# A change to a kernel

A Trainium2 kernel in Tile. Each change is traced through the code before it is run; then its result is given, and at the end why.

## The inputs

From the reference program:

~~~python
D_MODEL = 2048
BATCH = 1
SEQ = 256
DEPTH = 2
GRID_W = 64
POOL_WINDOWS = (2, 4, 8, 16)
POOL_GROUPS = 4
POOL_GROUP_W = D_MODEL // 16
POOL_W = POOL_GROUPS * POOL_GROUP_W
ATT_HEAD_DIM = 128
ATT_HEADS = (D_MODEL - POOL_W) // ATT_HEAD_DIM
ATT_KV_HEADS = 4
ATT_GROUP = ATT_HEADS // ATT_KV_HEADS
Q_W = ATT_HEADS * ATT_HEAD_DIM
KV_W = ATT_KV_HEADS * ATT_HEAD_DIM
Q_BLOCK = 128
ROPE_THETA = 10000.0
AB_IN_W = POOL_W + Q_W + 2 * KV_W
AB_OUT_W = POOL_W + Q_W
MLSTM_HEADS = 8
MLSTM_HEAD_DIM = D_MODEL // MLSTM_HEADS
MLSTM_W = MLSTM_HEADS * MLSTM_HEAD_DIM
MLSTM_CHUNK = 64
C_IN_W = 4 * MLSTM_W + 4 * MLSTM_HEADS
FORGET_BIAS = 3.0
D_FF = 5632
CONV_WIDTH = 3
NORM_EPS = 1e-6
kernel_name = "hybrid_pool_gqa_mlstm_convffn_encoder"
_drawn_inputs = setup_inputs
def setup_inputs(seed: int = 0) -> dict:
    key = jax.random.key(seed)
    ks = jax.random.split(key, 20)
    n_even = (DEPTH + 1) // 2
    n_odd = DEPTH // 2
    f32 = jnp.float32
    def dense(k, shape, fan_in):
        return jax.random.normal(k, shape, f32) * (fan_in ** -0.5)
    def gain(k, shape):
        return 1.0 + 0.02 * jax.random.normal(k, shape, f32)
    x = jax.random.normal(ks[0], (BATCH, SEQ, D_MODEL), f32)
    norm_mix = gain(ks[1], (DEPTH, D_MODEL))
    norm_ffn = gain(ks[2], (DEPTH, D_MODEL))
    w_in_ab = dense(ks[3], (n_even, D_MODEL, AB_IN_W), D_MODEL)
    pool_w = dense(ks[4], (n_even, POOL_GROUPS, POOL_GROUP_W, POOL_GROUP_W), POOL_GROUP_W)
    pool_scale = gain(ks[5], (n_even, POOL_W))
    q_norm = gain(ks[6], (n_even, ATT_HEAD_DIM))
    k_norm = gain(ks[7], (n_even, ATT_HEAD_DIM))
    w_out_ab = dense(ks[8], (n_even, AB_OUT_W, D_MODEL), AB_OUT_W)
    w_in_c = dense(ks[9], (n_odd, D_MODEL, C_IN_W), D_MODEL)
    gate_base = jnp.array([0.0, FORGET_BIAS, 0.0, FORGET_BIAS], f32)[None, :, None]
    b_gate_c = (gate_base + 0.1 * jax.random.normal(ks[10], (n_odd, 4, MLSTM_HEADS), f32)).reshape(
        n_odd, 4 * MLSTM_HEADS
    )
    h_norm_c = gain(ks[11], (n_odd, MLSTM_W))
    w_out_c = dense(ks[12], (n_odd, MLSTM_W, D_MODEL), MLSTM_W)
    w_up = dense(ks[13], (DEPTH, D_MODEL, 2 * D_FF), D_MODEL)
    conv_w = dense(ks[14], (DEPTH, CONV_WIDTH, 2 * D_FF), CONV_WIDTH)
    conv_b = 0.02 * jax.random.normal(ks[15], (DEPTH, 2 * D_FF), f32)
    w_down = dense(ks[16], (DEPTH, D_FF, D_MODEL), D_FF)
    return {
        "x": x,
        "norm_mix": norm_mix,
        "norm_ffn": norm_ffn,
        "w_in_ab": w_in_ab,
        "pool_w": pool_w,
        "pool_scale": pool_scale,
        "q_norm": q_norm,
        "k_norm": k_norm,
        "w_out_ab": w_out_ab,
        "w_in_c": w_in_c,
        "b_gate_c": b_gate_c,
        "h_norm_c": h_norm_c,
        "w_out_c": w_out_c,
        "w_up": w_up,
        "conv_w": conv_w,
        "conv_b": conv_b,
        "w_down": w_down,
    }
def setup_inputs(seed=0):
    import zlib
    import numpy as np
    out = dict(_drawn_inputs(seed))
    spreads = {}
    factors = {'pool_scale': 4.151,
     'q_norm': 8.0,
     'k_norm': 8.0,
     'h_norm_c': 23.05,
     'norm_ffn': 3.138,
     'conv_b': 3.208}
    for name, (base, spread) in spreads.items():
        noise = np.random.default_rng([zlib.crc32(name.encode()), seed]).standard_normal(out[name].shape)
        drawn = base * np.exp(spread * noise) if base else spread * noise
        out[name] = jnp.asarray(drawn.astype(out[name].dtype))
    for name, factor in factors.items():
        out[name] = (out[name] * factor).astype(out[name].dtype)
    return out
~~~

## The kernel

This version passes the check below. Parts that the changes do not touch are left out, as marked.

~~~python
from contextlib import ExitStack
import numpy as np
import concourse.bass as bass
import concourse.tile as tile
from concourse import mybir
from concourse._compat import with_exitstack
F32 = mybir.dt.float32
F32R = mybir.dt.float32r
AF = mybir.ActivationFunctionType
ALU = mybir.AluOpType
AX = mybir.AxisListType
PSUM = bass.MemoryType.PSUM
P = 128
D = 2048
S = 256
KT = D // P
GRID_W = 64
THETA = 10000.0
EPS = 1e-6
HD = 128
HEADS = 12
KVH = 4
GROUP = HEADS // KVH
WINDOWS = (2, 4, 8, 16)
MH = 8
MD = 256
DFF = 5632
FT = DFF // P
FCH = [4, 8, 8, 8, 8, 8]
CH = 8
NEG = -1.0e30
NGATE = 96 + 8
WARM = 5
ATT_PARTS = [[4 + h for h in range(8)], [0, 1, 2, 3], [4 + h for h in range(8, 12)]]
ML_PARTS = [list(range(12)), list(range(12, 16))]
NG = 4 * KT
NB = D // 512
C_ID = 0
C_ONE = C_ID + P
C_CONV = C_ONE + P
C_PSC = C_CONV + 2 * 88 * 4
C_HN = C_PSC + 4
NC_ALL = C_HN + 16
A_QN = 0
A_COS = A_QN + 512
A_PW = A_COS + 512
A_INV = A_PW + 512
NC_ATT = A_INV + 1024
M_MSK = 0
M_BG = M_MSK + 512
NC_ML = M_BG + 1
class Stream:
    def __init__(self, tc, wpool, spool, srcs, load_ahead, split_ahead):
        self.tc, self.nc, self.wpool, self.spool, self.srcs = tc, tc.nc, wpool, spool, srcs
        self.la, self.sa = load_ahead, split_ahead
        self.w, self.hl = {}, {}
        self.n_load = self.n_split = self.at = 0
        self.more = None
    def home(self, i, raw):
        if self.more is None or i >= self.more[2]:
            return self.wpool if raw else self.spool
        return ((self.wpool if i % 7 < 6 else self.more[0]) if raw else
                (self.spool if i % 5 < 4 else self.more[1]))
    def load(self, pieces=1):
        i = self.n_load
        src = self.srcs[i]
        kind, src = src if isinstance(src, tuple) else ("plain", src)
        width = src.shape[-1]
        n = width // pieces
        w = self.home(i, True).tile([P, CH * P], F32, tag="w", name=f"w{i}")
        for c in range(0, width, n):
            self.nc.sync.dma_start(w[:, c : c + n], src[:, c : c + n])
        self.w[i] = [w, n, width, kind, False]
        self.n_load += 1
    def sums(self, i):
        if i in self.w and not self.w[i][4] and self.w[i][3] != "plain":
            w, kind = self.w[i][0], self.w[i][3]
            l, r = w[:, 0:512], w[:, 512:1024]
            pin, add = self.tc.keep_in_program_order, self.nc.vector.tensor_add
            if kind == "sum":
                pin(add(r, r, l))
                self.sum = r
            if kind == "chain":
                pin(add(l, l, self.sum))
                pin(add(r, r, l))
            self.w[i][4] = True
    def split(self, then=None):
        i = self.n_split
        self.sums(i)
        w, n, width = self.w.pop(i)[:3]
        hl = self.home(i, False).tile([P, 2, CH * P], F32R, tag="hl", name=f"hl{i}")
        for c in range(0, width, n):
            (self.nc.vector.tensor_copy if i + c == 0 else self.nc.scalar.copy)(hl[:, 0, c : c + n], w[:, c : c + n])
            self.nc.vector.tensor_sub(hl[:, 1, c : c + n], w[:, c : c + n], hl[:, 0, c : c + n].bitcast(F32))
            then and then(c // n)
        self.hl[i] = hl
        self.n_split += 1
        self.sums(i + 1)
    def ahead(self, i, split=None):
        n = len(self.srcs)
        while self.n_load < min(n, i + self.la + 1):
            if self.n_load >= self.n_split + self.la - self.sa + 1:
                self.split()
            self.load()
        while self.n_split < min(n, i + (self.sa if split is None else split) + 1):
            self.split()
    def next(self):
        i = self.at
        self.ahead(i)
        self.at += 1
        return self.hl.pop(i)
class Weave:
    def __init__(self):
        self.t, self.q = 0.0, []
        self.free = {"pr": 2, "pt": 2, "qt": 2}
    def add(self, gen, delay=0.0):
        self.q.append([self.t + delay, gen])
    def wait(self, ready):
        while not ready():
            yield None
    def take(self, tag):
        yield from self.wait(lambda: self.free[tag])
        self.free[tag] -= 1
    def _run(self, e):
        try:
            d = next(e[1])
        except StopIteration:
            self.q.remove(e)
            return True
        e[0] = self.t + (d or 0.0)
        return d is not None
    def tick(self, dt):
        self.t += dt
        for e in list(self.q):
            if e[0] <= self.t and self._run(e):
                break
    def until(self, done):
        while not done():
            ran = False
            for e in sorted(self.q, key=lambda e: e[0]):
                self.t = max(self.t, e[0])
                ran = self._run(e)
                if ran:
                    break
            assert ran, "no task can run"
@with_exitstack
def trunk(ctx: ExitStack, tc: tile.TileContext, gx, xT, xn, call, catt, cml, weights, out):
    nc = tc.nc
    v, a, g, pe = nc.vector, nc.scalar, nc.gpsimd, nc.tensor
    def pool(name, bufs, **kw):
        return ctx.enter_context(tc.tile_pool(name=name, bufs=bufs, **kw))
# ... lines 152 to 156 left out
    smp = pool("small", 2)
    sm1 = pool("small1", 1)
    dram = pool("nd", 2, space=bass.MemoryType.DRAM)
    mmp = pool("mm", 2, space=PSUM)
    psp = pool("ps", 4, space=PSUM)
    cst = cp.tile([P, NC_ALL], F32, tag="call", name="cst")
    gcol = cp.tile([P, NG], F32, tag="gcol", name="gcol")
    a_x = actp.tile([P, KT, S], F32, tag="B1", name="xT")
    x = xp.tile([P, 2, D], F32, tag="x", name="x")
    st = Stream(tc, wp, sp, weights, 5, 2)
    gx0 = actp.tile([P, NG + 2 * S], F32, tag="B0", name="gx0")
# ... lines 168 to 178 left out
    wv = Weave()
    ident = cst[:, C_ID : C_ID + P]
    ones = cst[:, C_ONE : C_ONE + P]
    def gain(n, k):
        c = n * KT + k
        return gcol[:, c : c + 1]
    def mm(out_, lhsT, rhs, start, stop):
        pe.matmul(out_, lhsT, rhs, start=start, stop=stop, skip_group_check=True)
    def rsqrt(ss, n, scale, name):
        t = smp.tile([P, n], F32, tag=f"rv{n}", name=f"rv_{name}")
        v.tensor_scalar(t, ss, scale, EPS, ALU.mult, ALU.add)
        y = smp.tile([P, n], F32, tag=f"ry{n}", name=f"ry_{name}")
        g.tensor_tensor(y, t, mhalf[:, :n], ALU.pow)
        e = smp.tile([P, n], F32, tag=f"re{n}", name=f"re_{name}")
        v.tensor_mul(e, y, y)
        v.tensor_mul(e, e, t)
        v.tensor_scalar(e, e, -0.5, 1.5, ALU.mult, ALU.add)
        v.tensor_mul(e, e, y)
        return e
    mhalf = cp.tile([P, 8], F32, tag="mhalf", name="mhalf")
    v.memset(mhalf, -0.5)
    warm = x[:, 0, 0:256]
    v.memset(warm, 0.0)
    wps = psp.tile([P, 512], F32, tag="ps", name="wps")
    wact = smp.tile([P, 8], F32, tag="qss", name="wact")
    a.activation(wact, mhalf, AF.Copy)
    for i in range(WARM):
        pe.matmul(wps[:, :256], warm[:, :P], warm, start=True, stop=True, skip_group_check=True)
    class Norm:
        def __init__(self, n):
            self.n = n
            self.xx = actp.tile([P, KT, 2, S], F32R, tag="A", name=f"xx{n}")
            self.ss = smp.tile([P, 2, NB], F32, tag="nss", name=f"nss{n}")
            self.blocks, self.R, self.rcol = 0, None, None
        def at(self, k):
            wv.until(lambda: self.blocks > k // 4)
            return self.xx[:, k]
        def add(self, b):
            self.squares(b)
            wv.add(self.block(b), 3.0)
        def block(self, b):
            for k in (4 * b, 4 * b + 2):
                tr = psp.tile([P, 2, S], F32, tag="ps", name=f"xt{self.n}_{k}")
                for j in range(2):
                    for t in range(2):
                        c = (k + j) * P
                        pe.transpose(tr[:, j, t * P : t * P + P], x[:, t, c : c + P], ident)
                for j in range(2):
                    self.parts(k + j, tr[:, j])
                if k == 4 * b:
                    yield 0.5
            self.blocks += 1
        def parts(self, j, src):
            self.high(j, src, gain(self.n, j))
            self.low(j, src, gain(self.n, j))
        def high(self, j, src, gn):
            a.activation(self.xx[:, j, 0, :], src, AF.Copy, scale=gn)
        def low(self, j, src, gn):
            v.scalar_tensor_tensor(
                self.xx[:, j, 1, :], src, gn,
                self.xx[:, j, 0, :].bitcast(F32), ALU.mult, ALU.subtract)
        def squares(self, b):
            for t in range(2):
                sq = sm1.tile([P, 512], F32, tag="sq", name=f"sq{self.n}_{b}{t}")
                a.activation(sq, x[:, t, b * 512 : b * 512 + 512], AF.Square, accum_out=self.ss[:, t, b : b + 1])
        def finish(self):
            n = self.n
            yield from wv.wait(lambda: self.blocks == NB)
            s2 = smp.tile([P, 2], F32, tag="nsum", name=f"nsum{n}")
            v.tensor_reduce(s2, self.ss, AX.X, ALU.add)
            self.rcol = rsqrt(s2, 2, 1.0 / D, f"n{n}")
            yield 2.5
            if n % 2 == 0:
                rr = dram.tile([2, P], F32, tag="rr", name=f"rr{n}")
                g.dma_start(rr.rearrange("t p -> p t"), self.rcol)
                R = sm1.tile([P, S], F32, tag="R", name=f"R{n}")
                g.dma_start(R.rearrange("p (t q) -> p t q", t=2), rr.unsqueeze(0).to_broadcast([P, 2, P]))
                self.R = R
                return
            dg = sm1.tile([P, 2, P], F32, tag="dg", name=f"dg{n}")
            for t in range(2):
                v.tensor_scalar_mul(dg[:, t, :], ident, self.rcol[:, t : t + 1])
            yield 1.0
            pr = psp.tile([P, 512], F32, tag="ps", name=f"npr{n}")
            mm(pr[:, 0:S], ones, dg.rearrange("p a b -> p (a b)"), True, True)
            R = sm1.tile([P, S], F32, tag="R", name=f"R{n}")
            v.tensor_copy(R, pr[:, 0:S])
            self.R = R
    def stat_group(act, kts, name):
        ps = mmp.tile([P, 2, 2, S], F32, tag="mm", name=name)
        stat_part(ps, act, kts, True, True)
        return ps
    def stat_part(ps, act, kts, first, last):
        n = len(kts)
        hl = None
        for i, k in enumerate(kts):
            if i % 4 == 0:
                hl = st.next()
            src = act(k)
            c = (i % 4) * 2 * P
            for m in range(2):
                mm(ps[:, m].rearrange("p a b -> p (a b)"), hl[:, 0, c + m * P : c + m * P + P],
                   src.rearrange("p a b -> p (a b)"), first and i == 0, False)
            for m in range(2):
                mm(ps[:, m, 1, :], hl[:, 1, c + m * P : c + m * P + P], src[:, 0, :], False,
                   last and i == n - 1)
            wv.tick(0.645)
    def mov_part(ps, act, kts, first, last):
        n = len(kts)
        hl = None
        for i, k in enumerate(kts):
            if i % 2 == 0:
                hl = st.next()
            src, c = act(k), i % 2 * 512
            wh, wl = hl[:, 0, c : c + 512], hl[:, 1, c : c + 512]
            for t in range(2):
                xh, xl = (src[:, j, t * P : t * P + P] for j in range(2))
                mm(ps[:, t], xh, wh, first and i == 0, False)
                mm(ps[:, t], xh, wl, False, False)
                mm(ps[:, t], xl, wh, False, last and i == n - 1)
            wv.tick(1.29)
    def mov_group(act, name, width=512, before=None, after=None):
        ps = mmp.tile([P, 2, 512 if width > 256 else width], F32, tag="mm", name=name)
        per = CH * P // width
        hl = None
        for k in range(KT):
            if k % per == 0:
                before and before(k)
                hl = st.next()
                after and after(k)
            src = act(k)
            c = (k % per) * width
            terms = [(t, i, j) for t in range(2) for i, j in ((0, 0), (0, 1), (1, 0))]
            if before and k == 0:
                terms.sort(key=lambda e: e[1:])
            for t, i, j in terms:
                first, last = k == 0 and (width > 256 or t == 0), k == KT - 1 and (width > 256 or t == 1)
                mm(ps[:, t, :width], src[:, i, t * P : t * P + P], hl[:, j, c : c + width],
                   first and i + j == 0, last and i == 1)
            wv.tick(1.29 * width / 512)
        return ps
    def gather(tp, ps, name):
        tb = tp.tile([P, 2, S], F32, tag="tb", name=f"tb_{name}")
        a.copy(tb, ps[:, :, 1, :])
        v.tensor_add(tb, ps[:, :, 0, :], tb)
        return tb
    def bc(ap, n):
        return ap.unsqueeze(1).to_broadcast([ap.shape[0], n, ap.shape[1]])
    def residual(ps, b, eng=None):
        for t in range(2):
            xs = x[:, t, b * 512 : b * 512 + 512]
            v.tensor_add(xs, xs, ps[:, t])
    def out_proj(cat, norm, name, parts, ready):
        pss = [mmp.tile([P, 2, 512], F32, tag="mm", name=f"op{name}_{i}") for i in range(2)]
# ... lines 333 to 336 left out
        for b in range(NB):
            if b >= 2:
                ps = mmp.tile([P, 2, 512], F32, tag="mm", name=f"op{name}_{b}")
# ... lines 340 to 344 left out
    def attention_layer(norm, nxt):
        with ExitStack() as es:
            def lp(name, bufs):
                return es.enter_context(tc.tile_pool(name=name, bufs=bufs, reuse_waits="tile"))
            kp, tp, t1p = lp("att_c", 1), lp("att_t", 2), lp("att_1", 1)
            catb = []
            def cat(k):
                return catb[k // 8][:, k % 8]
            tab = kp.tile([P, 4, 2, P], F32, tag="tab", name="tab")
            def block(ps, ti, dst, name):
                rot = tp.tile([P, 2, 512], F32, tag="rot", name=f"rot_{name}")
                ss = smp.tile([P, 8], F32, tag="qss", name=f"qss_{name}")
                sq = sm1.tile([P, 512], F32, tag="sq", name=f"hsq_{name}")[:, :P]
# ... lines 358 to 361 left out
                for t in range(2):
                    t2 = t1p.tile([P, 512], F32, tag=f"qt2{t}", name=f"qt2_{name}{t}")
# ... lines 364 to 373 left out
                def scales():
                    s3 = ss.rearrange("p (t h) -> p t h", t=2)
                    rc = norm.rcol.unsqueeze(2).to_broadcast([P, 2, 4])
                    for _ in range(2):
                        v.tensor_mul(s3, s3, rc)
                    rq = rsqrt(ss, 8, 1.0 / HD, f"q{name}")
                    r3 = rq.rearrange("p (t h) -> p t h", t=2)
                    v.tensor_mul(r3, r3, rc)
                    return rq
                rq = None
                if name == "k":
                    yield from wv.wait(lambda: norm.blocks == NB)
                    fin = norm.finish()
                    yield next(fin)
# ... lines 388 to 393 left out
                for h2 in range(2):
                    if name != "k":
                        yield from wv.take("qt")
                    tr = psp.tile([P, 2, S], F32, tag="ps", name=f"tr_{name}{h2}")
# ... lines 398 to 410 left out
            def head(h, qt, hh, kt, vt, rq):
                yield from wv.take("pr")
                kv = h // GROUP
                sc = psp.tile([P, 2, S], F32, tag="ps", name=f"sc{h}")
# ... lines 415 to 420 left out
                mx = smp.tile([P, 2], F32, tag="mx", name=f"mx{h}")
# ... lines 422 to 424 left out
                pr = tp.tile([P, 2, S], F32, tag="pr", name=f"pr{h}")
                sm = smp.tile([P, 2], F32, tag="sm", name=f"sm{h}")
# ... lines 427 to 437 left out
                tr = psp.tile([P, 2, S], F32, tag="ps", name=f"ptr{h}")
# ... lines 439 to 441 left out
                pt = tp.tile([P, 2, 2, S], F32R, tag="pt", name=f"pt{h}")
                a.copy(pt[:, 0], tr)
                v.tensor_sub(pt[:, 1], tr, pt[:, 0].bitcast(F32))
                yield 3.5
                yield from wv.wait(lambda: "v" in done)
                wv.free["pt"] += 1
                ov = psp.tile([P, 2, S], F32, tag="ps", name=f"ov{h}")
# ... lines 449 to 458 left out
            def xx(k):
                return norm.xx[:, k]
            def ahead(k):
                if k + 3 < KT:
                    norm.parts(k + 2, a_x[:, k + 2])
                    norm.parts(k + 3, a_x[:, k + 3])
            def x_in(b):
                nc.sync.dma_start(x[:, :, b * 512 : b * 512 + 512], xn[:, :, b * 512 : b * 512 + 512])
            def squares(k):
                if k < 4:
                    x_in(k // 2 + 2)
                if 2 <= k < 10:
                    norm.squares(k // 2 - 1)
                if k == 8:
                    norm.blocks = NB
                if k == 10:
                    nc.sync.dma_start(cst[:, C_CONV:], call[:, C_CONV:])
            def tables(k):
                if k == 6:
                    nc.sync.dma_start(kc, catt[:, :A_PW])
                    nc.sync.dma_start(cst[:, :C_CONV], call[:, :C_CONV])
                if k >= 12:
                    x_in(k // 2 - 6)
                if k == 14:
                    for i in range(4):
                        gn = kc[:, A_QN + i * P : A_QN + (i + 1) * P]
                        tr = kc[:, A_COS + (i % 2) * 2 * P : A_COS + (i % 2 + 1) * 2 * P]
                        v.tensor_mul(tab[:, i], tr.rearrange("p (t d) -> p t d", t=2), bc(gn, 2))
            done = set()
            kt = kp.tile([P, 2, 4, S], F32R, tag="kt", name="kt")
            vt = kp.tile([P, 2, 2, 512], F32R, tag="vt", name="vt")
            def k_block(ps):
                yield from block(ps, 2, lambda h2: kt[:, :, 2 * h2 : 2 * h2 + 2, :], "k")
            def q_block(ps, qb, gap):
                yield from wv.wait(lambda: qb == 0 or f"q{qb - 1}" in done)
                qt = []
                def dst(i):
                    qt.append(tp.tile([P, 2, 2, S], F32R, tag="qt", name=f"qt{qb}{i}"))
                    return qt[i]
                rq = yield from block(ps, 0, dst, f"q{qb}")
                rs = smp.tile([P, 8], F32, tag="rs", name=f"rs{qb}")
# ... lines 500 to 504 left out
            def pool_group(ps, g2):
                if g2 == 0:
                    pw = tp.tile([P, 4, P], F32, tag="rot", name="pw")
                    a.dma_start(pw.rearrange("p g d -> p (g d)"), catt[:, A_PW : A_PW + 512])
                    inv = tp.tile([P, 4, S], F32, tag="rot", name="inv")
# ... lines 510 to 515 left out
                pad = tp.tile([P, 2, S + 16], F32, tag="q0", name=f"pad{g2}")
                for j in range(2):
# ... lines 518 to 525 left out
                    while n < w:
                        nx = t1p.tile([P, S + 16], F32, tag=(f"w{j}", f"qt2{j}")[n.bit_length() % 2],
# ... lines 528 to 536 left out
                py = psp.tile([P, 2, S], F32, tag="ps", name=f"py{g2}")
# ... lines 538 to 546 left out
            kc = tp.tile([P, A_PW], F32, tag="rot", name="katt")
# ... lines 548 to 550 left out
            def then(j):
                norm.low(*srcs[j])
                if j == 0:
                    norm.high(*srcs[1])
# ... lines 555 to 559 left out
            catb.extend(actp.tile([P, 8, 2, S], F32R, tag=f"B{i}", name=f"cat{i}") for i in range(2))
# ... lines 561 to 566 left out
            vf = tp.tile([P, 2, 512], F32, tag="rot", name="vf")
# ... lines 568 to 571 left out
            def v_done():
                yield 2.5
                done.add("v")
# ... lines 575 to 578 left out
            for g2 in range(2):
                wv.add(pool_group(stat_group(xx, list(range(KT)), f"pool{g2}"), g2))
            need = [set(range(8)), {"pool0", "pool1"}, set(range(8, 12))]
            def ready(i):
                wv.until(lambda: need[i] <= done)
            out_proj(cat, nxt, "0", ATT_PARTS, ready)
    def mlstm_layer(norm, nxt):
        with ExitStack() as es:
            def lp(name, bufs):
                return es.enter_context(tc.tile_pool(name=name, bufs=bufs, reuse_waits="tile"))
            kp, tp, t1p = lp("ml_c", 1), lp("ml_t", 2), lp("ml_1", 1)
            kc = kp.tile([P, NC_ML], F32, tag="kc", name="kml")
            a.dma_start(kc, cml)
            catb = [actp.tile([P, 8, 2, S], F32R, tag=f"B{i}", name=f"mcat{i}") for i in range(2)]
            def cat(k):
                return catb[k // 8][:, k % 8]
            def xx(k):
                return norm.at(k)
            gd = es.enter_context(tc.tile_pool(name="ml_d", bufs=1, space=bass.MemoryType.DRAM)).tile(
                [40, S], F32, tag="gd", name="gd")
            gate = []
            def gates(ps):
                gn = t1p.tile([P, 2, P], F32, tag="arg", name="gn")
# ... lines 602 to 607 left out
                tr = psp.tile([P, S], F32, tag="ps", name="gtr")[:NGATE]
                for t in range(2):
                    pe.transpose(tr[:, t * P : t * P + P], gn[:, t, :NGATE], ident)
                pre = kp.tile([NGATE, S], F32, tag="pre", name="pre")
                v.tensor_scalar_add(pre, tr, kc[:NGATE, M_BG : M_BG + 1])
                ra = t1p.tile([40, 4, S], F32, tag="og", name="rows_a")
                rb = t1p.tile([40, 4, S], F32, tag="at", name="rows_b")
# ... lines 615 to 631 left out
                gr = kp.tile([40, S], F32, tag="gr", name="gr")
# ... lines 633 to 635 left out
                cols = psp.tile([P, 2, 2, 40], F32, tag="ps", name="cols")
# ... lines 637 to 641 left out
                mc = kp.tile([P, 2, 8, 2, 2], F32, tag="mc", name="mc")
# ... lines 643 to 647 left out
            def scaled(ps, name, scale):
                u = gather(tp, ps, name)
                v.scalar_tensor_tensor(u, u, scale, bc(norm.R, 2), ALU.mult, ALU.mult)
                r = tp.tile([P, 2, 2, S], F32R, tag=name[0] + "hl", name=f"hl_{name}")
                a.copy(r[:, 0], u)
                v.tensor_sub(r[:, 1], u, r[:, 0].bitcast(F32))
                return r
# ... lines 655 to 660 left out
            def head(h, q, kk, vt, hh):
                yield from wv.wait(lambda: gate)
                gr, mc = gate
                G = t1p.tile([P, 2, S], F32, tag="G", name=f"G{h}")
# ... lines 665 to 667 left out
                arg = t1p.tile([P, 6 * P], F32, tag="arg", name=f"arg{h}")
# ... lines 669 to 673 left out
                qk = psp.tile([P, 2, S], F32, tag="ps", name=f"qk{h}")
# ... lines 675 to 680 left out
                den = smp.tile([P, 4], F32, tag="den", name=f"den{h}")
# ... lines 682 to 684 left out
                r = smp.tile([P, 4], F32, tag="denr", name=f"denr{h}")
# ... lines 686 to 688 left out
                A = t1p.tile([P, 2, S], F32, tag="Amat", name=f"A{h}")
# ... lines 690 to 695 left out
                tr = psp.tile([P, 2, S], F32, tag="ps", name=f"atr{h}")
# ... lines 697 to 699 left out
                at = t1p.tile([P, 2, 2, S], F32R, tag="at", name=f"at{h}")
# ... lines 701 to 703 left out
                av = psp.tile([P, 2, MD], F32, tag="ps", name=f"av{h}")
# ... lines 705 to 711 left out
                ss = smp.tile([P, 2], F32, tag="hss", name=f"hss{h}")
                hn = tp.tile([P, 2, MD], F32, tag="hn", name=f"hn{h}")
# ... lines 714 to 719 left out
            def gated(ps, heads):
                og = t1p.tile([P, 2, len(heads) * MD], F32, tag="og", name=f"og{heads[0]}")
# ... lines 722 to 724 left out
                for i, h in enumerate(heads):
                    o = og[:, :, i * MD : i * MD + MD]
                    v.tensor_scalar_add(o, o, 1.0)
                    for t in range(2):
                        tc.keep_in_program_order(v.reciprocal(o[:, t], o[:, t]))
                        yield 2.5
                    yield from wv.wait(lambda: h in hns)
                    hn = hns[h]
                    tc.keep_in_program_order(v.tensor_mul(hn, hn, o))
                    yield 4.5
                    tr = psp.tile([P, 2, S], F32, tag="ps", name=f"htr{h}")
# ... lines 736 to 744 left out
                    done.add(h)
            hns, done = {}, set()
            wv.add(norm.finish(), 6.0)
            for hp in range(MH // 2):
                vf = t1p.tile([P, 2, 512], F32, tag="vf", name=f"mvf{hp}")
                for c, n in ((0, MD + 32), (MD, MD)) if hp == 0 else ((0, 512),):
                    ps = mov_group(xx, f"mv{hp}_{c}", n)
                    if hp + c == 0:
                        wv.until(lambda: norm.rcol is not None)
                        wv.add(gates(ps))
                    n = min(n, 512 if hp else MD)
                    for t in range(2):
                        a.activation(vf[:, t, c : c + n], ps[:, t, :n], AF.Copy, scale=norm.rcol[:, t : t + 1])
                vt = t1p.tile([P, 2, 2, 512], F32R, tag="vt", name=f"mvt{hp}")
                a.copy(vt[:, 0], vf)
                v.tensor_sub(vt[:, 1], vf, vt[:, 0].bitcast(F32))
                if hp == 0:
                    nrcol = kp.tile([P, 2], F32, tag="nrcol", name="nrcol")
# ... lines 763 to 769 left out
            def ready(i):
                wv.until(lambda: set(range(6 + 2 * i)) <= done)
            out_proj(cat, nxt, "1", ML_PARTS, ready)
    def ffn_layer(layer, norm, nxt):
        with ExitStack() as es:
            def lp(name, bufs):
                return es.enter_context(tc.tile_pool(name=name, bufs=bufs, reuse_waits="tile"))
            tp = lp(f"ff{layer}", 2)
            xsp = cp1 = lp(f"fs{layer}", 1)
            def cw(tl, j):
                c = C_CONV + layer * 88 * 4 + tl * 4 + j
                return cst[:, c : c + 1]
            def xx(k):
                return norm.at(k)
            def tail(u, f, gt, i):
                y = tp.tile([P, 2, S], F32, tag="y", name=f"y{layer}_{f}")
                for j in range(2):
                    tl = f + j * FT
                    a.activation(y[:, j, :], u[:, j, :], AF.Identity, scale=cw(tl, 1), bias=cw(tl, 3))
                    v.scalar_tensor_tensor(y[:, j, 1:S], u[:, j, 0 : S - 1], cw(tl, 0), y[:, j, 1:S],
                                           ALU.mult, ALU.add)
                    v.scalar_tensor_tensor(y[:, j, 0 : S - 1], u[:, j, 1:S], cw(tl, 2), y[:, j, 0 : S - 1],
                                           ALU.mult, ALU.add)
                s_ = y[:, 0, :]
                a.activation(s_, s_, AF.Silu)
                v.tensor_mul(s_, s_, y[:, 1, :])
                a.copy(gt[:, i, 0, :], s_)
                v.tensor_sub(gt[:, i, 1, :], s_, gt[:, i, 0, :].bitcast(F32))
            def up(f, gt, i):
                ps = mmp.tile([P, 2, 2, S], F32, tag="mm", name=f"up{layer}_{f}")
                for q in range(KT // 4):
                    stat_part(ps, xx, list(range(4 * q, 4 * q + 4)), q == 0, q == KT // 4 - 1)
                    if q < KT // 4 - 1:
                        yield
                wv.until(lambda: norm.R is not None)
                u = gather(tp, ps, f"up{layer}_{f}")
                v.tensor_mul(u, u, bc(norm.R, 2))
                tail(u, f, gt, i)
            def sums():
                vv = actp.tile([P, 2, KT // 2, S], F32, tag="B1", name=f"v{layer}")
                for h in range(2):
                    ks = slice(8 * h, 8 * h + 8)
                    tc.keep_in_program_order(
                        v.tensor_add(vv[:, 0], norm.xx[:, ks, 0, :].bitcast(F32), norm.xx[:, ks, 1, :].bitcast(F32)))
                    yield 5.0
                    q = vv[:, 0].rearrange("p (a k) (t c) -> p a k t c", k=2, t=2)
                    a11, a21, a12, a22 = (q[:, :, k, t, :] for k in range(2) for t in range(2))
                    raw = vv[:, 1].rearrange("p k s -> p (k s)").rearrange("p (j a c) -> p j a c", j=4, a=4)
                    s1, s2, s3, s4 = (raw[:, j] for j in range(4))
                    v.tensor_sub(s1, a21, a22)
                    v.tensor_add(s3, a11, a21)
                    yield 3.0
                    v.scalar_tensor_tensor(s2, s1, -1.0, a11, ALU.mult, ALU.subtract)
                    v.tensor_sub(s4, s3, a12)
                    v.tensor_sub(s4, s4, a22)
                    yield 4.0
                    for j in range(4):
                        hi, lo = (sx[:, j, 4 * h : 4 * h + 4, i, :] for i in range(2))
                        a.copy(hi, raw[:, j])
                        v.tensor_sub(lo, raw[:, j], hi.bitcast(F32))
                        yield 2.0
            def product(bank, act, w, c, first, last):
                (xh, xl), (wh, wl) = act, (w[:, j, c : c + 512] for j in range(2))
                mm(bank, xh, wh, first, False)
                mm(bank, xh, wl, False, False)
                mm(bank, xl, wh, False, last)
                wv.tick(0.68)
            def block_of(k, t):
                return [norm.xx[:, k, j, t * P : t * P + P] for j in range(2)]
            def sum_of(j, p):
                return [sx[:, j, p, i, :] for i in range(2)]
            def quads(fs, gt, i0, name):
                def bank(j):
                    return psp.tile([P, 512], F32, tag="ps", name=f"p{j}_{name}")
                def part(j):
                    return cp1.tile([P, 512], F32, tag=f"c{j}", name=f"c{j}_{name}")
                m = KT // 2
                r0, r1 = norm.rcol[:, 0:1], norm.rcol[:, 1:2]
                for p in range(m):
                    ends = p == 0, p == m - 1
                    hl = st.next()
                    if p == 0:
                        b1, b5 = bank(1), bank(5)
                    product(b1, block_of(2 * p, 0), hl, 0, *ends)
                    product(b5, sum_of(0, p), hl, 512, *ends)
                    yield
                    hl = st.next()
                    if p == 0:
                        b6, b4 = bank(6), bank(4)
                    product(b6, sum_of(1, p), hl, 0, *ends)
                    product(b4, block_of(2 * p + 1, 1), hl, 512, *ends)
                    if p == m - 1:
                        c12, c21, c22 = part(12), part(21), part(22)
                        a.activation(c12, b1, AF.Copy, scale=n0)
                        a.activation(c21, b1, AF.Copy, scale=r1)
                        a.activation(c22, b5, AF.Copy, scale=r1)
                        v.scalar_tensor_tensor(c12, b6, n0, c12, ALU.mult, ALU.add)
                    yield
                for p in range(m):
                    hl = st.next()
                    product(b5, sum_of(3, p), hl, 0, False, p == m - 1)
                    product(b6, sum_of(2, p), hl, 512, False, p == m - 1)
                    if p == m - 1:
                        v.scalar_tensor_tensor(c21, b6, r1, c21, ALU.mult, ALU.add)
                        v.tensor_add(c22, c22, c21)
                        v.scalar_tensor_tensor(c21, b4, r1, c21, ALU.mult, ALU.subtract)
                        v.scalar_tensor_tensor(c12, b5, n0, c12, ALU.mult, ALU.add)
                    yield
                    if p % 2:
                        hl = st.next()
                        for n in range(2):
                            product(b1, block_of(2 * (p - 1 + n) + 1, 0), hl, n * 512, False, p - 1 + n == m - 1)
                        if p == m - 1:
                            c11 = part(11)
                            a.activation(c11, b1, AF.Copy, scale=r0)
                            wv.add(finish(c12, c22, fs[2:], gt, i0 + 2, name), 3.0)
                            wv.add(finish(c11, c21, fs[:2], gt, i0, name), 5.0)
                        yield
            def finish(top, bottom, fs, gt, i0, name):
                for n, f in enumerate(fs):
                    tr = psp.tile([P, 2, S], F32, tag="ps", name=f"tr{layer}_{f}")
                    for j in range(2):
                        for t, src in enumerate((top, bottom)):
                            c = (2 * j + n) * P
                            pe.transpose(tr[:, j, t * P : t * P + P], src[:, c : c + P], ident)
                    u = tp.tile([P, 2, S], F32, tag="tb", name=f"tb_{layer}_{f}")
                    a.copy(u, tr)
                    tail(u, f, gt, i0 + n)
                    yield 2.5
            def down_end(gt, b, kts):
                parts = [(0, 0, 512), (1, 0, 512)]
                pss = [psp.tile([P, 512], F32, tag="ps", name=f"end{i}") for i in range(2)]
                n = len(kts)
                def terms(i, k, hl):
                    t, c0, c1 = parts[i]
                    ps = pss[i][:, : c1 - c0]
                    wh, wl = (hl[:, j, k % 2 * 512 + c0 : k % 2 * 512 + c1] for j in range(2))
                    xh, xl = (gt[:, k, j, t * P : t * P + P] for j in range(2))
                    mm(ps, xh, wh, k == kts[0], False)
                    mm(ps, xh, wl, False, False)
                    mm(ps, xl, wh, False, k == kts[-1])
                for k in kts[:-2]:
                    if k % 2 == 0:
                        hl = st.next()
                    for i in range(2):
                        terms(i, k, hl)
                hl = st.next()
                for i, (t, c0, c1) in enumerate(parts):
                    for k in kts[-2:]:
                        terms(i, k, hl)
                    xs = x[:, t, b * 512 + c0 : b * 512 + c1]
                    v.tensor_add(xs, xs, pss[i][:, : c1 - c0])
                    nc.sync.dma_start(out[:, t, b * 512 + c0 : b * 512 + c1], xs)
            def down(c, gt, b):
                kts = list(range(FCH[c]))
                last = c == len(FCH) - 1
                if last and nxt is None and b == NB - 1:
                    down_end(gt, b, kts)
                    return
                ps = mmp.tile([P, 2, 512], F32, tag="mm", name=f"dn{layer}_{c}_{b}")
                for k in range(0, len(kts), 2):
                    mov_part(ps, lambda k: gt[:, k], kts[k : k + 2], k == 0, k == len(kts) - 2)
                    if k < len(kts) - 2:
                        yield
                residual(ps, b)
                if last and nxt is None:
                    nc.sync.dma_start(out[:, :, b * 512 : b * 512 + 512], x[:, :, b * 512 : b * 512 + 512])
                elif last:
                    nxt.add(b)
                yield
            wv.add(norm.finish(), 4.0)
            sx = xsp.tile([P, 4, KT // 2, 2, P], F32R, tag="sx", name=f"sx{layer}")
            n0 = xsp.tile([P, 64], F32, tag="n0", name=f"n0_{layer}")[:, 0:1]
            def sums_ready():
                yield from wv.wait(lambda: norm.R is not None)
                v.tensor_scalar_mul(n0, norm.rcol[:, 0:1], -1.0)
                yield from sums()
            wv.add(sums_ready(), 14.0)
            st.la, st.sa, st.more = 7, 3, (lp(f"fw{layer}", 1), lp(f"fh{layer}", 1), st.at + len(_ffn_plan()))
            gts, run = {}, {}
            for step in _ffn_plan():
                kind, c = step[:2]
                if kind != "d" and c not in gts:
                    gts[c] = actp.tile([P, 8, 2, S], F32R, tag=f"B{c % 2}", name=f"g{layer}_{c}")
                key = step[:3]
                if key not in run:
                    f0 = sum(FCH[:c])
                    run[key] = (up(f0 + step[2], gts[c], step[2]) if kind == "n" else
                                down(c, gts[c], step[2]) if kind == "d" else
                                quads([f0 + 4 + j for j in range(4)], gts[c], 4, f"{layer}_{c}"))
                next(run[key], None)
            for e in run.values():
                assert next(e, None) is None
            st.la, st.sa, st.more = 5, 2, None
    norms = [Norm(0), None]
    norms[1] = Norm(1)
    attention_layer(norms[0], norms[1])
    norms.append(Norm(2))
    ffn_layer(0, norms[1], norms[2])
    norms.append(Norm(3))
    mlstm_layer(norms[2], norms[3])
    ffn_layer(1, norms[3], None)
def _stat(w, kts):
    k = len(kts)
    t = w.reshape(k, P, 2, P)[:, :, :, :]
    return t.reshape(k // 4, 4, P, 2, P).transpose(0, 2, 1, 3, 4).reshape(k // 4, P, CH * P)
def _mov(w):
    return w.reshape(-1, 2, P, 512).transpose(0, 2, 1, 3).reshape(-1, P, CH * P)
def _out_chunks(w, parts):
    t = w.reshape(KT, P, D)
    def some(kts, c):
        return _mov(t[kts][:, :, c : c + 512].reshape(len(kts) * P, 512))
    out = [some(kts, c) for kts in parts for c in (0, 512)]
    return np.concatenate(out + [some(sum(parts, []), c) for c in range(1024, D, 512)])
def _att_chunks(w_in, w_out):
    pool_w, q_w = 512, HEADS * HD
    cols = [pool_w + q_w, pool_w, pool_w + q_w + 512, pool_w + 512, pool_w + 1024]
    a = [_mov(w_in[:, c : c + 512]) for c in cols]
    a += [_stat(w_in[:, c : c + 256], range(KT)) for c in (0, 256)]
    return np.concatenate(a), _out_chunks(w_out, ATT_PARTS)
def _ml_chunks(w_in, w_out):
    a = []
    for hp in range(MH // 2):
        c = 2 * D + hp * 512
        a.append(_mov(w_in[:, c : c + 512]) if hp else _stat(w_in[:, c + MD : c + 512], range(KT)))
        for h in (2 * hp, 2 * hp + 1):
            for part in (0, 1):
                c = part * D + h * MD
                a.append(_stat(w_in[:, c : c + 256], range(KT)))
        wo = w_in[:, 3 * D + hp * 512 : 3 * D + hp * 512 + 512]
        a.append(_mov(wo))
    return np.concatenate(a), _out_chunks(w_out, ML_PARTS)
def _up_chunks(w):
    t = w.reshape(KT // 4, 4, P, 2, FT, P)
    return np.ascontiguousarray(t.transpose(4, 0, 2, 1, 3, 5)).reshape(FT * (KT // 4), P, CH * P)
def _down_chunks(w):
    out, k0 = [], 0
    for n in FCH:
        rows = w[k0 * P : (k0 + n) * P]
        out += [_mov(rows[:, c : c + 512]) for c in range(0, D, 512)]
        k0 += n
    return np.concatenate(out)
UNITS = {2: (1, 3), 4: (3, 5)}
def _ffn_plan():
    slots, begin = [], []
    for c, n in enumerate(FCH):
        begin.append(len(slots))
        whole = n - 4 * (c in UNITS)
        fill = [("n", c, i) for i in range(whole)]
        if c:
            per = whole // NB
            fill = sum(([*fill[per * b : per * b + per], ("d", c - 1, b)] for b in range(NB)), [])
        for e in fill:
            slots += [e] * (4 if e[0] == "n" else FCH[e[1]] // 2)
    begin.append(len(slots))
    here = [[] for _ in slots]
    m = KT // 2
    for c, (c0, c1) in UNITS.items():
        lo, hi = begin[c0] + 2, begin[c1] - 7
        one, two = 2 * m, m + m // 2
        step = (hi - lo - 3) / (one + two)
        for k in range(one + two):
            here[int(lo + k * step + (3 if k >= one else 0))].append(("s", c, 0))
    plan = []
    for e, extra in zip(slots, here):
        plan += [e] + extra
    for b in range(NB):
        plan += [("d", len(FCH) - 1, b)] * (FCH[-1] // 2)
    return plan
def _quad_chunks(w):
    one, two, three = [], [], []
    for c in UNITS:
        f = sum(FCH[:c]) + FCH[c] - 4
        t = w.reshape(KT // 2, 2, P, 2, FT, P)[:, :, :, :, f : f + 4]
        t = t.reshape(KT // 2, 2, P, 2, 2, 2, P).transpose(0, 1, 4, 2, 3, 5, 6).reshape(KT // 2, 2, 2, P, 512)
        b11, b12, b21, b22 = (t[:, k, n] for k in range(2) for n in range(2))
        def side(l, r):
            return np.concatenate([l, r], axis=2)
        one.append(np.stack([side(b11, b12), side(b22, b21)], axis=1))
        two.append(side(b22, b12))
        three.append(side(b21[0::2], b21[1::2]))
    return [np.ascontiguousarray(np.stack(e)) for e in (one, two, three)]
def _ffn_order(up, dn, one, two, three):
    pos, seq = {}, []
    m = KT // 2
    d0 = [sum(FCH[:c]) // 2 * NB for c in range(len(FCH))]
    for step in _ffn_plan():
        kind, c, i = step
        n = pos.get(step, 0)
        pos[step] = n + 1
        if kind == "n":
            seq.append(up[(sum(FCH[:c]) + i) * 4 + n])
        elif kind == "d":
            seq.append(dn[d0[c] + i * (FCH[c] // 2) + n])
        else:
            u = list(UNITS).index(c)
            if n < 2 * m:
                seq.append((("sum", "chain")[n % 2], one[u, n // 2, n % 2]))
            else:
                n -= 2 * m
                seq.append(three[u, n // 3] if n % 3 == 2 else ("sum", two[u, n // 3 * 2 + n % 3]))
    return seq
def _constants():
    rows = S // GRID_W
    row = np.repeat(np.arange(rows), GRID_W).astype(np.float32)
    col = np.tile(np.arange(GRID_W), rows).astype(np.float32)
    half = HD // 2
    inv = (1.0 / (np.float32(THETA) ** (np.arange(0, half, 2, dtype=np.float32) / np.float32(half)))).astype(np.float32)
    ar, ac = row[:, None] * inv[None, :], col[:, None] * inv[None, :]
    ang = np.concatenate([ar, ar, ac, ac], axis=-1).astype(np.float32)
    cos, sin = np.cos(ang), np.sin(ang)
    sign = np.tile(np.repeat(np.array([-1.0, 1.0], np.float32), 32), 2)
    sin = sin * sign[None, :]
    cs = np.stack([cos.reshape(2, P, HD), sin.reshape(2, P, HD)])
    cs = cs.transpose(2, 0, 1, 3).reshape(P, 512).astype(np.float32)
    t = np.arange(S)
    cnt = np.stack([np.clip(t + w // 2, 0, S) - np.clip(t - w // 2, 0, S) for w in WINDOWS])
    invc = np.broadcast_to((np.float32(1.0) / cnt.astype(np.float32)).reshape(1, -1), (P, 4 * S))
    i = np.arange(P)
    low = np.where(i[None, :] <= i[:, None], 0.0, NEG).astype(np.float32)
    up = np.where(i[None, :] >= i[:, None], 0.0, NEG).astype(np.float32)
    z = np.zeros((P, P), np.float32)
    masks = np.concatenate([z, low, up, z], axis=1)
    return cs, invc, masks
def kernel(**inputs):
    import concourse.bacc as _bacc
    from concourse.bass_utils import run_bass_kernel_spmd as _run
    f32 = np.float32
    i = {k: np.ascontiguousarray(val) for k, val in inputs.items()}
    cs, invc, masks = _constants()
    def per_part(vec):
        return vec.reshape(-1, P).T
# ... lines 1102 to 1111 left out
    def rolled(vec):
        return vec.reshape(2, 2, 32)[:, ::-1].reshape(HD)
    def rep(vec):
        return np.broadcast_to(vec.reshape(1, -1), (P, vec.size))
# ... lines 1116 to 1135 left out
    for l in range(2):
        arrays[f"up{l}"] = _up_chunks(i["w_up"][l])
        arrays[f"dn{l}"] = _down_chunks(i["w_down"][l])
        for j, w in enumerate(_quad_chunks(i["w_up"][l])):
            arrays[f"q{j}{l}"] = w
    arrays = {k: np.ascontiguousarray(val) for k, val in arrays.items()}
    nc = _bacc.Bacc("TRN2", target_bir_lowering=False, num_devices=1)
    t = {k: nc.dram_tensor(f"in_{k}", val.shape, F32, kind="ExternalInput").ap() for k, val in arrays.items()}
    o = nc.dram_tensor("out", (P, 2, D), F32, kind="ExternalOutput").ap()
    def chunks(name):
        return [t[name][j] for j in range(arrays[name].shape[0])]
    def ffn(l):
        return _ffn_order(chunks(f"up{l}"), chunks(f"dn{l}"), *(t[f"q{j}{l}"] for j in range(3)))
# ... lines 1149 to 1151 left out
    with tile.TileContext(nc, schedule_with_timeline_sim=True) as tc:
        trunk(tc, t["gx"], t["xT"], t["xn"], t["call"], t["catt"], t["cml"], weights, o)
    r = _run(nc, [{f"in_{k}": val for k, val in arrays.items()}], core_ids=[0])
    y = r.results[0]["out"]
    return np.ascontiguousarray(y.transpose(1, 0, 2)).reshape(1, S, D)
~~~

## The check

Each version is built for the chip and then run in the instruction-level simulator with its race detector on. The run must end, and the outputs must be finite and agree with the reference within bounds. A version can fail by a data race, a semaphore race, a deadlock, NaN or inf, wrong values, a read of memory that it has not written, or a refusal by the build. The simulator fills memory that was never written with NaN and refuses most reads of bytes that still belong to an earlier tile. Tile gives a tile its slot at its first write; tiles of one tag take their slots in the order in which the code first writes them, while other ready work may be reordered; a deadlock over slots is found when the kernel is built.

## Change 1, to the kernel above

~~~diff
--- before.py
+++ after.py
@@ -255,7 +255,8 @@
                 g.dma_start(R.rearrange("p (t q) -> p t q", t=2), rr.unsqueeze(0).to_broadcast([P, 2, P]))
                 self.R = R
                 return
-            dg = sm1.tile([P, 2, P], F32, tag="dg", name=f"dg{n}")
+            dg = sm1.tile([P, 2 * P + 16], F32, tag="dg", name=f"dg{n}")[:, : 2 * P]
+            dg = dg.rearrange("p (t q) -> p t q", t=2)
             for t in range(2):
                 v.tensor_scalar_mul(dg[:, t, :], ident, self.rcol[:, t : t + 1])
             yield 1.0
@@ -847,6 +848,9 @@
                 r0, r1 = norm.rcol[:, 0:1], norm.rcol[:, 1:2]
                 for p in range(m):
                     ends = p == 0, p == m - 1
+                    if p == 0:
+                        wv.until(lambda: not late)
+                        late.update((0, 2))
                     hl = st.next()
                     if p == 0:
                         b1, b5 = bank(1), bank(5)
@@ -896,6 +900,7 @@
                     a.copy(u, tr)
                     tail(u, f, gt, i0 + n)
                     yield 2.5
+                late.discard((i0 - 4) % 4)
             def down_end(gt, b, kts):
                 parts = [(0, 0, 512), (1, 0, 512)]
                 pss = [psp.tile([P, 512], F32, tag="ps", name=f"end{i}") for i in range(2)]
@@ -946,7 +951,7 @@
                 yield from sums()
             wv.add(sums_ready(), 14.0)
             st.la, st.sa, st.more = 7, 3, (lp(f"fw{layer}", 1), lp(f"fh{layer}", 1), st.at + len(_ffn_plan()))
-            gts, run = {}, {}
+            gts, run, late = {}, {}, set()
             for step in _ffn_plan():
                 kind, c = step[:2]
                 if kind != "d" and c not in gts:
@@ -1009,7 +1014,7 @@
         out += [_mov(rows[:, c : c + 512]) for c in range(0, D, 512)]
         k0 += n
     return np.concatenate(out)
-UNITS = {2: (1, 3), 4: (3, 5)}
+UNITS = {2: (18, 64), 4: (68, 112), 5: (116, 160)}
 def _ffn_plan():
     slots, begin = [], []
     for c, n in enumerate(FCH):
@@ -1024,8 +1029,7 @@
     begin.append(len(slots))
     here = [[] for _ in slots]
     m = KT // 2
-    for c, (c0, c1) in UNITS.items():
-        lo, hi = begin[c0] + 2, begin[c1] - 7
+    for c, (lo, hi) in UNITS.items():
         one, two = 2 * m, m + m // 2
         step = (hi - lo - 3) / (one + two)
         for k in range(one + two):
~~~

### Trace

1. Hunks in order.
 - `Norm.finish`: the `dg` tile becomes [P, 272], sliced to 256 columns and viewed as [P, 2, 128]; pool `small1`, tag "dg".
 - `quads`: at `p == 0` adds `wv.until(lambda: not late)` and `late.update((0, 2))`.
 - `finish`: ends with `late.discard((i0 - 4) % 4)`.
 - `ffn_layer`: creates `late = set()`.
 - `UNITS`: gains chunk 5 and carries absolute slot ranges (18, 64), (68, 112), (116, 160).
 - `_ffn_plan`: takes `(lo, hi)` directly. This moves every quad step, and with it the moment `finish` writes `gts[c]` (tags B0/B1).

2. `dg`. The two `tensor_scalar_mul` writes cover columns 0..127 and 128..255. The matmul reads `dg.rearrange("p a b -> p (a b)")`, which is 256 contiguous columns with strides 128 and 1. The 16 extra columns are never read, and the growth is 64 bytes. Both writes precede the read, so this closes.

3. `late`. `quads` and `finish` are closures of `ffn_layer`, and `late` is bound before the plan loop first calls them. The two finishes carry `i0 + 2 = 6` and `i0 = 4`, so `(6-4)%4 = 2` and `(4-4)%4 = 0` are discarded, matching the update. Could `until` spin? It picks runnable tasks from `wv.q`, and the previous unit's finishes sit there with only timed yields, so the trace-time loop ends. The main loop, not a Weave task, calls `quads`, so no generator re-enters itself. In code order the previous unit's `tr` tiles in `ps` now always precede the next unit's banks, which suits four `ps` slots. This closes at trace time; it orders code only.

4. Slot counts. With `FCH = [4, 8, 8, 8, 8, 8]` and chunks 2, 4 and 5 in `UNITS`:
 - c=0: 4 ups of 4 = 16 slots, 0..15.
 - c=1: per b 8 + 2, 40 slots, 16..55.
 - c=2: per b 4 + 4, 32 slots, 56..87.
 - c=3: per b 8 + 4, 48 slots, 88..135.
 - c=4: 32 slots, 136..167.
 - c=5: 32 slots, 168..199.
 Each unit has 16 + 12 = 28 steps. `quads` yields 16 times in the first loop and 8 + 4 in the second, also 28, so the closing `assert next(e, None) is None` holds.

5. Chunk order. `_ffn_order` and `_quad_chunks` both iterate `UNITS`, so chunk 5 gets index 2 with f = 36 + 8 - 4 = 40, and `quads` uses `f0 + 4 = 40`. The spacing 43/28 or 41/28 exceeds 1, so each slot receives at most one quad step, and "chain" follows its "sum" more closely than under the old spacing of about 2.1 to 2.5. The data agree.

6. Where each unit's last step falls, `int(lo + 27*step + 3)`:
 - unit 2: 18 + 41.46 + 3, slot 62.
 - unit 4: 68 + 39.54 + 3, slot 110.
 - unit 5: 116 + 39.54 + 3, slot 158.
 The finishes are queued there with delays 3.0 and 5.0, and each tail writes `gt[:, i, 0, :]` of `gts[c]`.

7. Who holds the slot that `gts[c]` needs? `gts[c]` uses tag `f"B{c % 2}"` in `actp`, whose creation is left out. Its count can be bounded. With two bufs, A would be 64 KiB and B0 plus B1 64 KiB. Adding `x` 16, `sx` 32, `y` and `tb` 8, `c11..c22` 8, fw/fh 12, and one each of w and hl (4 + 8) gives 216 KiB. The Trainium skill's SBUF page puts about 208 KiB per partition as usable, so the passing kernel has one slot per tag there.

8. Unit 2 against `gts[0]` on B0. `("d", 0, 3)` reads it at slots 54..55. The first write of `gts[2]` is the tail of `n(2, 0)` at slot 59, and the finishes come after 62. The order is clean.

9. Unit 4 against `gts[2]` on B0. The readers are `("d", 2, b)` inside chunk 3: b=0 at 96..99, b=1 at 108..111, b=2 at 120..123, b=3 at 132..135. The finishes are queued at 110. Slot 111 advances the clock by 2 × 1.29, and slot 112 (`n(3, 4)`) by 4 × 0.645. Tails therefore run near +3 and +5.5 for one finish and +5 and +7.5 for the other, all by about slot 114. So the first write of `gts[4]` is coded before the last eight `d(2, ...)` steps, which still read `gts[2]`. In the old plan the unit ended near slot 160, after 135.

10. Could Tile merely delay the write by reordering? The `a.copy(gt[:, i, 0, :], s_)` must wait until `d(2, 3)` has read `gts[2]`. Can `d(2, 2)` be scheduled ahead of it? Follow the shared tags, each with two slots (`lp(f"ff{layer}", 2)`, `pool("mm", 2, ...)`):
 - `y`: the first two finish tails write their `y`, and each keeps it until the copy and subtraction into `gt` run. Both slots are held.
 - `tb`: the first two `u` are released once their `y` is computed. The third and fourth tails fill `tb` by `a.copy(u, tr)`, but `tail` cannot write a third `y`. Both `tb` slots are held.
 - `mm`: `n(3, 4)` (112..115) fills `ps`, then `gather` needs a `tb` and cannot have one, so its `mm` slot stays. `n(3, 5)` (116..119) takes the other `mm` slot and also cannot gather.
 - `d(2, 2)` at slot 120 allocates `ps = mmp.tile(...)`, a third `mm`, and gets none.

11. The cycle is closed: `gts[4]` waits for `gts[2]`, whose last readers include `d(2, 2)`; that waits for `mm`, held by `n(3, 4)`, waiting for `tb`, held by the last finish tails, waiting for `y`, held by the first tails, which wait to write `gts[4]`. Tiles of a tag are first written in code order, so `d(2, 2)` cannot overtake in `mm`, nor `n(3, 4)` in `tb`. `late` does not look at `gts[2]` at all; it waits for trace-time generators only.

12. Unit 5 has the same shape on B1: finishes queued at slot 158, while `("d", 3, 3)` reads `gts[3]` at 164..167. It is met later, so it does not decide. The hidden part of `out_proj` and the other left-out blocks do not enter this cycle.

13. Weighing: the `dg`, `late` and chunk-order edits are sound. The cycle in step 11 involves slot counts and code order only, with no dependence on timing beyond the finishes landing before slot 120, where there is a margin of about six slots. The forecast is that the build will find a deadlock over slots in the first FFN layer, around unit 4's finish.

Verdict before the run: it deadlocks (chance of passing: 4 in 100).

### Result

The version deadlocked.

~~~text
DeadlockException: Deadlock detected!
Tile g0_4_4560 (needed by I-5879, InstTensorCopy from kernel.py::797) is waiting for a slot of tag 'B0' of pool 'act' (bufs=1); all of that tag's slots are held by g0_2_2949.
Tile y0_35_5928 (needed by I-5929, InstActivation from kernel.py::789) is waiting for a slot of tag 'y' of pool 'ff0' (bufs=2); all of that tag's slots are held by y0_32_5900, y0_34_5870.
Tile tb_up0_24_6013 (needed by I-6014, InstTensorCopy from kernel.py::323) is waiting for a slot of tag 'tb' of pool 'ff0' (bufs=2); all of that tag's slots are held by tb_0_33_5956, tb_0_35_5926.
Tile w272_6266 (needed by I-6267, InstDMACopy from kernel.py::72) is waiting for a slot of tag 'w' of pool 'fw0' (bufs=1); all of that tag's slots are held by w265_6133.
Tile hl264_6201 (needed by I-6202, InstTensorCopy from kernel.py::93) is waiting for a slot of tag 'hl' of pool 'fh0' (bufs=1); all of that tag's slots are held by hl259_6101.
Tile dn0_2_2_6170 (needed by I-6176, InstMatmult from kernel.py::186) is waiting for a slot of tag 'mm' of pool 'mm' (bufs=2); all of that tag's slots are held by up0_24_5853, up0_25_6028.
Tile w270_6229 (needed by I-6230, InstDMACopy from kernel.py::72) is waiting for a slot of tag 'w' of pool 'wraw' (bufs=6); all of that tag's slots are held by w262_6086, w264_6122, w266_6171, w267_6188, w268_6199, w269_6218.
If the tiles on a line above must be live at the same time, raise bufs= for their tag or give some of them another tag.
  line 1156, in kernel: with tile.TileContext(nc, schedule_with_timeline_sim=True) as tc:
~~~

## Trying a fix

Step 11 found this cycle: `g0_4` waits for `g0_2` on B0, `dn0_2_2` for the `mm` slots of `up0_24` and `up0_25`. A repair must put unit 4's finishes after slot 135 and unit 5's (step 12) after 167, each before its chunk's down steps.

~~~diff
--- before.py
+++ after.py
@@ -1015,5 +1015,5 @@
         k0 += n
     return np.concatenate(out)
-UNITS = {2: (18, 64), 4: (68, 112), 5: (116, 160)}
+UNITS = {2: (18, 64), 4: (68, 139), 5: (142, 193)}
 def _ffn_plan():
     slots, begin = [], []
~~~

Unit 4's last step moves to slot 136, after `d(2, 3)`; unit 5 starts at 142 and ends at 191, after `d(3, 3)` and before `d(5, 0)` at 200. All readers of `gts[2]` and `gts[3]` are then coded before the writes that replace them. No tile grows. Unit 4 keeps the passing kernel's spacing, 68/28. The remaining risk is a fault hidden behind the deadlock, such as the third unit's rounding or the weight stream's shifted order. Chance of passing: 77 in 100.

The patched version passed the check.

The run confirms that the new ranges remove the deadlock for the check; the patched version was not run on a chip. The cause's "must" for unit 5 "after 167" is not proven: step 11's cycle does not follow there, and no run tested that move alone. Nor is "after slot 135" proven for unit 4: tails coded after `n(3, 6)` gathers at slot 127 and before `("d", 2, 3)` at 132 would leave only `n(3, 7)` holding an `mm` slot. That was not run either. Given up: unit 4 ends at slot 136 instead of 110, and unit 5 covers 142 to 191 instead of 116 to 158.

## Why change 1 failed

Code order decides: tiles of one tag are first written as the code writes them, so where a tag has one slot, every reader of the old tile should come before the new tile's first write, or be able to start without the work that waits for that write. Here `d(2, 2)` could not start, since both `mm` slots waited for that work. Before the change, `begin[c1] - 7` put unit 4's last step at 158, past the last reader at 135. The literal `4: (68, 112)` dropped that bound; the patch restores the order.

On a chip. The build stops while the instructions are being ordered, so no program exists and nothing reaches a chip.

The trace in hindsight. The forecast was right and its cause is the reported one. Steps 9 to 11 decided it. Step 7's one slot per tag, reached from a byte bound because the pool line is left out, is confirmed by `bufs=1`.

Step 1 says "This moves every quad step", which is one step too many: the first step of unit 2 stays at slot 18.

Step 12 is false: "Unit 5 has the same shape on B1". After slot 158 the only `up` before `("d", 3, 3)` (164 to 167) is `n(4, 3)` (160 to 163), so one `up` holds one `mm` slot and the other comes free after `("d", 3, 2)`. The cycle of step 11 does not follow there; not run. The patched version puts that unit's last step at 191, past 167.

Step 13's margin is too wide. The cycle of step 11 needs all four tails coded before `n(3, 4)` gathers at the end of slot 115, not before slot 120. By the clock of step 9 the fourth tail comes at the end of slot 113, so about two slots are left and not six. By the same reasoning, if at most one of the tails came before that gather but all four before `n(3, 5)` gathers, `n(3, 5)` and `n(3, 6)` would hold the `mm` slots and `n(3, 7)` and `("d", 2, 3)` would be blocked; not run.

To carry over. When a change moves when work is emitted into a tile whose tag has one slot, compute the slot of its first write and of the last reader of the tile before it. If the write comes first, follow the shared two-slot tags to see whether that reader can still start.
